# A change to a kernel

A Trainium2 kernel in raw Bass. Each change is traced through the code before it is run; then its result is given, and at the end why.

## The inputs

From the reference program:

~~~python
D_MODEL = 1024
BATCH = 1
SEQ = 1024
DEPTH = 2
EPS = 1e-6
Q_BLOCK = 128
HEAD_DIM = 64
MIX_WIDTH = D_MODEL
A_V = 2 * HEAD_DIM
A_WIDTH = MIX_WIDTH // 2
A_HEADS = A_WIDTH // A_V
B_WINDOWS = (2, 4, 8, 16)
B_GROUPS = len(B_WINDOWS)
B_WIDTH = MIX_WIDTH - A_WIDTH
B_GROUP_DIM = B_WIDTH // B_GROUPS
EVEN_IN = 2 * (2 * A_HEADS * HEAD_DIM) + A_WIDTH + B_WIDTH
C_WIDTH = MIX_WIDTH // 2
CONV_W = 3
D_WIDTH = MIX_WIDTH - C_WIDTH
D_HEADS = D_WIDTH // HEAD_DIM
D_BRANCHES = ((128, 1), (512, 4), (2048, 16))
ODD_IN = 3 * C_WIDTH + 3 * D_WIDTH
D_FF = -(-8 * D_MODEL // (3 * 256)) * 256
N_EVEN = (DEPTH + 1) // 2
N_ODD = DEPTH // 2
kernel_name = "hybrid_diffattn_pool_shortconv_dilated"
_drawn_inputs = setup_inputs
def setup_inputs(seed: int = 0) -> dict:
    key = jax.random.key(seed)
    ks = jax.random.split(key, 24)
    f32 = jnp.float32
    def nrm(k, shape, scale):
        return jax.random.normal(k, shape, f32) * scale
    return {
        "x": nrm(ks[0], (BATCH, SEQ, D_MODEL), 1.0),
        "norm_mix": 1.0 + nrm(ks[1], (DEPTH, D_MODEL), 0.05),
        "norm_ffn": 1.0 + nrm(ks[2], (DEPTH, D_MODEL), 0.05),
        "ev_w_in": nrm(ks[3], (N_EVEN, D_MODEL, EVEN_IN), D_MODEL ** -0.5),
        "ev_w_out": nrm(ks[4], (N_EVEN, MIX_WIDTH, D_MODEL), MIX_WIDTH ** -0.5),
        "ev_q_gain": 1.0 + nrm(ks[5], (N_EVEN, HEAD_DIM), 0.05),
        "ev_k_gain": 1.0 + nrm(ks[6], (N_EVEN, HEAD_DIM), 0.05),
        "ev_lambda_q1": nrm(ks[7], (N_EVEN, HEAD_DIM), 0.1),
        "ev_lambda_k1": nrm(ks[8], (N_EVEN, HEAD_DIM), 0.1),
        "ev_lambda_q2": nrm(ks[9], (N_EVEN, HEAD_DIM), 0.1),
        "ev_lambda_k2": nrm(ks[10], (N_EVEN, HEAD_DIM), 0.1),
        "ev_subln_gain": 1.0 + nrm(ks[11], (N_EVEN, A_V), 0.05),
        "ev_pool_w": nrm(ks[12], (N_EVEN, B_GROUPS, B_GROUP_DIM, B_GROUP_DIM), B_GROUP_DIM ** -0.5),
        "ev_pool_scale": 1.0 + nrm(ks[13], (N_EVEN, B_WIDTH), 0.1),
        "od_w_in": nrm(ks[14], (N_ODD, D_MODEL, ODD_IN), D_MODEL ** -0.5),
        "od_w_out": nrm(ks[15], (N_ODD, MIX_WIDTH, D_MODEL), MIX_WIDTH ** -0.5),
        "od_conv_w": nrm(ks[16], (N_ODD, CONV_W, C_WIDTH), CONV_W ** -0.5),
        "od_q_gain": 1.0 + nrm(ks[17], (N_ODD, HEAD_DIM), 0.05),
        "od_k_gain": 1.0 + nrm(ks[18], (N_ODD, HEAD_DIM), 0.05),
        "ffn_w_gate": nrm(ks[19], (DEPTH, D_MODEL, D_FF), D_MODEL ** -0.5),
        "ffn_w_up": nrm(ks[20], (DEPTH, D_MODEL, D_FF), D_MODEL ** -0.5),
        "ffn_w_down": nrm(ks[21], (DEPTH, D_FF, D_MODEL), D_FF ** -0.5),
    }
def setup_inputs(seed=0):
    import zlib
    import numpy as np
    out = dict(_drawn_inputs(seed))
    spreads = {}
    factors = {'ev_lambda_k1': 170.816,
     'ev_lambda_q2': 6.904,
     'ev_lambda_k2': 8.0,
     'od_q_gain': 8.0,
     'od_k_gain': 8.0,
     'ev_lambda_q1': 64.0}
    for name, (base, spread) in spreads.items():
        noise = np.random.default_rng([zlib.crc32(name.encode()), seed]).standard_normal(out[name].shape)
        drawn = base * np.exp(spread * noise) if base else spread * noise
        out[name] = __import__('jax').numpy.asarray(drawn.astype(out[name].dtype))
    for name, factor in factors.items():
        out[name] = (out[name] * factor).astype(out[name].dtype)
    return out
~~~

## The kernel

This version passes the check below. Parts that the changes do not touch are left out, as marked.

~~~python
from contextlib import ExitStack
import numpy as np
import concourse.bass as bass
from concourse import mybir
F32 = mybir.dt.float32
F32R = mybir.dt.float32r
BF16 = mybir.dt.bfloat16
ALU = mybir.AluOpType
ACT = mybir.ActivationFunctionType
AX_X = mybir.AxisListType.X
P = 128
TOK = 1024
D = 1024
NT = TOK // P
KC = D // P
HALF = 512
FF = 2816
FC = FF // P
FG = FC // 2
EPS = 1e-6
MASKED = -1.0e30
HD = 64
UNITS = 4
POOL_W = (2, 4, 8, 16)
BRANCHES = ((128, 1), (512, 4), (2048, 16))
LAMBDA_INIT = 0.2
# ... lines 27 to 40 left out
    small = np.concatenate([slopes.reshape(-1), inv.reshape(-1)]).astype(np.float32)
# ... lines 42 to 44 left out
        self.eng, self.sem, self.n, self.reg = eng, sem, 0, 0
    def did(self, ins):
        ins.then_inc(self.sem, 1)
        self.n += 1
    def wait(self):
        self.eng.wait_ge(self.sem, self.reg + self.n if not isinstance(self.reg, int) else self.n)
# ... lines 51 to 53 left out
def trunk(nc, a, out):
    ctx = ExitStack()
    with ctx:
        base = (nc.sbuf_base + 31) // 32 * 32
        names = {}
        def at(name, shape, dt, offset):
            size = int(np.prod(shape[1:])) * (2 if dt == BF16 else 4)
            names[name] = (offset, size)
            return nc.alloc_sbuf_tensor_at(name, shape, dt, offset=base + offset)
        KB = 1024
        oX, oHH, oHL = 0, 32 * KB, 64 * KB
# ... lines 65 to 67 left out
        X = at("X", [P, NT, D], F32, oX)
        HH = at("HH", [P, KC, TOK], F32R, oHH)
        HL = at("HL", [P, KC, TOK], F32R, oHL)
# ... lines 71 to 74 left out
        Y = at("Y", [P, NT, HALF], F32, oA)
# ... lines 76 to 80 left out
        U = at("U", [P, 4, TOK], F32, oB)
# ... lines 82 to 86 left out
        V = at("V", [P, NT, HALF], F32, oV)
        RG = at("RG", [P, 2, KC, P], F32, oRG)
        SQ = [at(f"SQ{b}", [P, HALF], F32, oRG + 2 * KB * b) for b in range(2)]
        QN = [at(f"QN{b}", [P, HALF], F32, oRG + 4 * KB + 2 * KB * b) for b in range(2)]
        QST = [at(f"QST{m}", [P, TOK], F32R, oRG + 4 * KB * m) for m in range(2)]
# ... lines 92 to 98 left out
        DIST = at("DIST", [P, TOK], F32, oT)
        MASK = at("MASK", [P, TOK], F32, oT + 4 * KB)
        GB = at("GB", [P, D], F32, oK)
        JUNK = at("JUNK", [P, D], BF16, oK + 4 * KB)
        PW = at("PW", [P, 4, P], F32, oK + 4 * KB)
        IDN = at("IDN", [P, P], F32, oK + 6 * KB)
        so = [oK + 6 * KB + 512]
        def small(name, n):
            t = at(name, [P, n], F32, so[0])
            so[0] += (4 * n + 31) // 32 * 32
            return t
        K1 = [[at(f"K1{b}{m}", [P, TOK], F32R, oHH + 16 * KB * b + 4 * KB * m) for m in range(2)] for b in range(2)]
        K2 = [[at(f"K2{b}{m}", [P, TOK], F32R, oHH + 16 * KB * b + 8 * KB + 4 * KB * m) for m in range(2)] for b in range(2)]
# ... lines 112 to 118 stand in the diff
        RST = small("RST", NT)
        QSS = small("QSS", 2 * 8)
        QMS = small("QMS", 2 * 8)
# ... lines 122 to 128 stand in the diff
        SCB = small("SCB", 2)
        YSS = small("YSS", 32)
        YRS = small("YRS", 32)
        LM = small("LM", 6)
        LV = at("LV", [P, 4, HD], F32, oB)
        LJ = at("LJ", [P, HD], F32, oB + 2 * KB)
        assert base + so[0] <= nc.sbuf_top, (base + so[0], nc.sbuf_top)
        PS = ctx.enter_context(nc.psum_tensor("PS", [P, 8 * HALF], F32))
        def bank(b, n=1):
            return PS[:, b * HALF:(b + n) * HALF]
        def sem(name):
            return ctx.enter_context(nc.semaphore(name))
        def sems(name, n=2):
            return [sem(f"{name}{i}") for i in range(n)]
        X_PARTS = ((0, 1), (1, 2), (2, 4), (4, 8))
        X_PART = [q for q, (t0, t1) in enumerate(X_PARTS) for _t in range(t0, t1)]
        x_in = sems("x_in", 4)
        const_in = sem("const_in")
        lam_in = sem("lam_in")
        gain_in = sems("gain_in", 4)
        consts_ok = sem("consts_ok")
        lam_sum, lam_exp = sem("lam_sum"), sem("lam_exp")
        idn_ok = sem("idn_ok")
        sq_done = sem("sq_done")
# ... lines 153 to 155 left out
        tp_done = sem("tp_done")
        hh_done = sem("hh_done")
        ht_done = sem("ht_done")
        wv_raw, wv_hi, wv_lo = sems("wv_raw"), sem("wv_hi"), sem("wv_lo")
        v_pe, v_out = sem("v_pe"), sem("v_out")
# ... lines 161 to 163 left out
        uc_done = sem("uc_done")
        wq_raw = [sems("wq_raw0"), sems("wq_raw1")]
        wq_hi, wq_lo, wq_pe = sem("wq_hi"), sem("wq_lo"), sems("wq_pe")
        qk_pe, qk_sq, qk_ms, qk_rs, qk_n, qk_tp = (sem(n) for n in ("qk_pe", "qk_sq", "qk_ms", "qk_rs", "qk_n", "qk_tp"))
        bank_free = sems("bank_free")
# ... lines 169 to 174 stand in the diff
        c_ok = sem("c_ok")
        t_pe = [sems("t_peA"), sems("t_peB")]
        t_ea = [sems("t_eaA"), sems("t_eaB")]
        t_ed = [sems("t_edA"), sems("t_edB")]
        o_pe = [sems("o_peA"), sems("o_peB")]
# ... lines 180 to 186 stand in the diff
        gu_raw, w_hi, w_lo, gu_pe = sems("gu_raw"), sems("w_hi"), sems("w_lo"), sems("gu_pe")
        silu_ok, mul_ok, hid_hi, hid_lo = sems("silu_ok"), sems("mul_ok"), sems("hid_hi"), sems("hid_lo")
        wd_raw, wd_hi, wd_lo = sems("wd_raw"), sems("wd_hi"), sems("wd_lo")
        fd_pe, fd_add = sems("fd_pe"), sems("fd_add")
        dve_seq = sem("dve_seq")
        att_seq = sems("att_seq")
        out_done = sem("out_done")
        waited = sem("waited")
# ... lines 195 to 198 left out
        QK_COL = (0, 1536)
        JOBS = ([1536 + P * j for j in range(4)],
# ... lines 201 to 213 stand in the diff
            return QK[own, row, c0:c1], dst[own, c0:c1], dst[other, c0:c1]
        TURNS = [(m, i, c) for i in range(NT) for m in range(2) for c in range(i // 4 + 1)]
        def turn_bank(L, m, i, c):
            return bank(4 + c) if L == 0 else bank(4 + TURNS.index((m, i, c)) % 3)
        def weighed(L, m, i):
            return bank(6 + i % 2)[:, 0:P] if L == 0 else bank(7)[:, 0:HD]
        def norm_banks(n, t):
            b = 2 * (t % 2) + (4 if n % 2 == 1 and t >= NT - 2 else 0)
            return bank(b, 2)
# ... lines 223 to 231 left out
        def _(sp):
# ... lines 233 to 240 left out
            for L in range(2):
# ... lines 242 to 261 left out
                for s in range(2):
                    for q in range(4):
# ... lines 264 to 266 left out
                        col = QK_COL[L] + HALF * s
                        sp.dma_start(RQ[r % 2][:], wi[:, 2 * q:2 * q + 2, col:col + HALF]).then_inc(wq_raw[L][r % 2], 16)
# ... lines 269 to 290 stand in the diff
                wdv = a["ffn_w_down"][L].rearrange("(g r p) n -> g p r n", r=2, p=P)
                def load_gu(c):
                    sp.dma_start(RG[:, 0], wgv[:, :, bass.ds(c * P, P)]).then_inc(gu_raw[L], 16)
                    sp.dma_start(RG[:, 1], wuv[:, :, bass.ds(c * P, P)]).then_inc(gu_raw[L], 16)
                def load_gu_next(c):
                    sp.wait_ge(w_lo[L], c)
                    load_gu(c)
# ... lines 298 to 305 stand in the diff
                    sp.dma_start(RD[:], wo[OUT_ORDER[L][g]]).then_inc(wo_raw[L], 16)
                load_gu_next(1)
# ... lines 308 to 326 left out
            for t in range(NT):
                sp.wait_ge(fd_add[1], 4 + (FG - 1) * OUT_BANKS + 2 * t + 2)
                sp.dma_start(ov[:, t, :], X[:, t, :]).then_inc(out_done, 16)
            sp.wait_ge(out_done, 16 * NT)
        @block.gpsimd
# ... lines 332 to 338 stand in the diff
                for t in range(NT):
                    pool.wait_ge(ms_done, NT * n + t + 1)
                    nc.gpsimd.tensor_tensor(RST[:, t:t + 1], MSQ[:, t:t + 1], EXPO[:, 0:1], ALU.pow).then_inc(rs_done, 1)
            for L in range(2):
                norm_power(2 * L)
                with pool.Fori(0, NT) as i:
                    for b in range(2):
                        pool.wait_ge(qk_ms, 2 * NT * L + 2 * i + b + 1)
                        nc.gpsimd.tensor_tensor(QRS[:, 8 * b:8 * b + 8], QMS[:, 8 * b:8 * b + 8], EXPO[:, 0:8],
                                                ALU.pow).then_inc(qk_rs, 1)
# ... lines 349 to 362 stand in the diff
            def mm3(dst, lh, ll, rh, rl, first, last):
                pe.matmul(dst, lh, rh, start=first, stop=False)
                pe.matmul(dst, lh, rl, start=False, stop=False)
                return pe.matmul(dst, ll, rh, start=False, stop=last)
            def columns(wh, wl, b0, halves=(0, 1), ks=range(KC)):
                for n in halves:
                    for k in ks:
                        ts = slice(HALF * n, HALF * n + HALF)
                        last = mm3(bank(b0 + n), wh[:, k, :], wl[:, k, :], HH[:, k, ts], HL[:, k, ts], k == 0, k == KC - 1)
                return last
            def norm_transpose(n, t):
# ... lines 374 to 378 left out
                src = (T0, T1)[t % 2]
                for k in range(KC):
                    last = pe.transpose(norm_banks(n, t)[:, P * k:P * k + P], src[:, P * k:P * k + P], IDN[:])
# ... lines 382 to 427 left out
            def weigh(L, m, u, g, h, i):
# ... lines 429 to 431 left out
                if L == 0:
                    pe.wait_ge(o_ok[0][0], g + i + 1)
                else:
                    pe.wait_ge(o_ok[1 - m][1], g + i + 2 + m)
                w, off = (P, u * P) if L == 0 else (HD, u * P + HD * m)
                for j in range(i + 1):
                    last = pe.matmul(weighed(L, m, i), PT[m][:, P * j:P * j + P], V[:, j, bass.ds(off, w)],
                                     start=(j == 0), stop=(j == i))
                last.then_inc(o_pe[m][L], 1)
            for L in range(2):
                for f in ja_free[L] + [s_mx[0][L], s_mx[1][L]]:
                    pe.sem_inc(f, 1)
                for f in (t_pe[0][L], t_pe[1][L], o_ok[0][L], o_ok[1][L]):
                    pe.sem_inc(f, 2)
# ... lines 446 to 452 stand in the diff
                        if t < NT:
                            norm_transpose(0, t)
                        if t >= 2:
                            value_tile(0, t - 2)
                else:
# ... lines 458 to 460 left out
                    for t in range(NT + 2):
                        if t < NT:
                            down_tile(HIDh, HIDl, 0, WOh, WOl, t, (FG - 1) * OUT_BANKS, fd_pe[0], fd_add[0])
                        if t == NT:
                            pe.wait_ge(fd_add[0], 4 + FG * OUT_BANKS)
# ... lines 466 to 480 left out
                with pe.Fori(0, 2) as s:
                    def qk_turn(t):
                        pe.wait_ge(qk_n, 2 * NT * L + NT * s + t + 1)
                        for j in range(4):
                            last = pe.transpose(bank(t)[:, P * j:P * j + P], QN[t % 2][:, P * j:P * j + P], IDN[:])
                        last.then_inc(qk_tp, 1)
                    for q in range(4):
                        pe.wait_ge(wq_lo, 8 * L + 4 * s + q + 1)
                        for t in range(NT):
                            if q == 0:
                                pe.wait_ge(bank_free[L], NT * s + t + 1)
# ... lines 492 to 494 left out
                            for r in range(2):
                                last = mm3(bank(t), HH[:, 2 * q + r, ts], HL[:, 2 * q + r, ts], WQh[q % 2][:, r, :], WQl[q % 2][:, r, :],
                                           q == 0 and r == 0, q == 3 and r == 1)
                            if q == 3:
                                last.then_inc(qk_pe, 1)
                                if t >= 4:
                                    qk_turn(t - 4)
                        if q < 3:
# ... lines 503 to 514 stand in the diff
                        score(L, 1, b, g, 0)
                        if L == 0:
                            score(0, 0, b, g, 1)
# ... lines 518 to 523 stand in the diff
                                if i > 0:
                                    weigh(L, 0, u, g, h, i - 1)
# ... lines 526 to 528 left out
                            else:
# ... lines 530 to 534 left out
                                if i < NT - 1:
                                    score(L, 1, b, g, i + 1)
# ... lines 537 to 573 stand in the diff
                    if g == 3:
# ... lines 575 to 582 stand in the diff
                def gate_up(c, p, b=0):
# ... lines 584 to 586 left out
                def down_half(grp, s, s_mod):
# ... lines 588 to 591 left out
                    for t in range(4 * (s_mod % 2), 4 * (s_mod % 2) + 4):
                        down_tile(HIDh, HIDl, 2 * (s_mod // 2 % 2), wh, wl, t, grp * OUT_BANKS, fd_pe[L], fd_add[L])
# ... lines 594 to 620 left out
        def _(act):
# ... lines 622 to 625 left out
            def copy(dst, src, **kw):
                return nc.scalar.activation(dst, src, ACT.Copy, **kw)
# ... lines 628 to 661 left out
            for L in range(2):
# ... lines 663 to 684 left out
                for j in range(jobs):
# ... lines 686 to 688 left out
                    if L == 0:
                        if j > 0:
                            act.wait_ge(uc_done, j)
                        copy(T0[:], PS[:, 1024 * (j % 2):1024 * (j % 2) + 1024]).then_inc(ja_free[0][j % 2], 1)
                    elif j % 3 == 0:
                        if j > 0:
                            act.wait_ge(ja_free[1][1], 1 + j // 3)
                        copy(T0[:], bank(0, 2)).then_inc(ja_free[1][0], 1)
# ... lines 697 to 699 left out
                def qk_out(s, t):
                    act.wait_ge(qk_tp, 2 * NT * L + NT * s + t + 1)
# ... lines 702 to 707 stand in the diff
                        split_qk(L, r)
                    for t in range(NT):
# ... lines 710 to 712 left out
                        nc.scalar.activation(SQ[t % 2][:], bank(t), ACT.Square).then_inc(qk_sq, 1)
                        if t >= 5:
                            qk_out(s, t - 5)
                    if s == 0:
# ... lines 717 to 728 stand in the diff
                        following = (1 - b, 2 if b else 2 * it + 1)
                        def expo(m, i):
                            act.wait_ge(s_mx[m][L], g + i + 2)
                            c = m + 2 * (i % 2)
                            pr = PR[m][i % 2][:, 0:P * (i + 1)]
                            nc.scalar.activation(pr, pr, ACT.Exp, bias=NMX[:, c:c + 1], scale=-1.0,
                                                 accum_out=DEN[:, c:c + 1]).then_inc(s_ex[m][L], 1)
                        def turned(m, i):
                            act.wait_ge(t_pe[m][L], g + i + 3)
                            w = P * (i + 1) if L == 0 else min(HALF, P * (i + 1))
                            src = PS[:, 4 * HALF:4 * HALF + w] if L == 0 else turn_bank(1, m, i, 0)[:, 0:w]
                            copy(PT[m][:, 0:w], src).then_inc(t_ea[m][L], 1)
# ... lines 741 to 746 stand in the diff
                        for i in range(NT):
                            if L == 0:
# ... lines 749 to 753 left out
                                if i > 0:
# ... lines 755 to 761 stand in the diff
                                    expo(0, i + 1)
                                turned(1, i)
                                if i < NT - 1:
# ... lines 765 to 781 stand in the diff
                    copy(HH[:, (0, 4)[L] + j, :], PS[:, 1024 * (j % 2):1024 * (j % 2) + 1024], **kw).then_inc(yt_hi, 1)
                def split_o(g):
                    act.wait_ge(wo_raw[L], 16 * (g + 1))
                    if g == 0:
# ... lines 786 to 825 stand in the diff
                def split_gu(c, p):
# ... lines 827 to 829 left out
                    elif isinstance(c, int) and c == 1:
                        act.wait_ge(od_pe[L], 3 * OUT_BANKS)
                    else:
                        act.wait_ge(gu_pe[L], c - 1)
                    copy(WGh[p][:], RG[:]).then_inc(w_hi[L], 1)
                def split_d(g):
                    act.wait_ge(wd_raw[L], 16 * g + 16)
                    last = isinstance(g, int) and g == FG - 1
# ... lines 838 to 879 left out
        def _(dve):
            seq = Tally(dve, dve_seq)
            v = nc.vector
            def low(dst, src, hi):
                return v.tensor_tensor(dst, src, hi.bitcast(F32), ALU.subtract)
# ... lines 885 to 891 stand in the diff
                    v.tensor_tensor_reduce(out=LJ[:], in0=LV[:, 2 * j, :], in1=LV[:, 2 * j + 1, :], scale=1.0, scalar=0.0,
                                           op0=ALU.mult, op1=ALU.add, accum_out=LM[:, j:j + 1]).then_inc(lam_sum, 1)
                    dve.wait_ge(lam_sum, j + 1)
            def norm_mean(n, t):
                dve.wait_ge(sq_done, NT * n + t + 1)
                v.tensor_scalar(MSQ[:, t:t + 1], SSQ[:, t:t + 1], 1.0 / D, EPS, ALU.mult, ALU.add).then_inc(ms_done, 1)
# ... lines 898 to 921 left out
            def add(done, added, n, t, h):
                dve.wait_ge(done, n + 1)
                xs = X[:, t, HALF * h:HALF * h + HALF]
                v.tensor_tensor(xs, bank(4 + h + 2 * (t % 2)), xs, ALU.add).then_inc(added, 1)
            for L in range(2):
# ... lines 927 to 997 left out
                def qk_apply(s, t):
# ... lines 999 to 1002 left out
                    if L == 0:
                        dst = QN[b][:].rearrange("p (h m d) -> p m h d", m=2, d=HD)
                        src = bank(t).rearrange("p (m h d) -> p m h d", m=2, d=HD)
                        by = QRS[:, 8 * b:8 * b + 8].rearrange("p (m h o) -> p m h o", m=2, o=1).broadcast_to([P, 2, 4, HD])
                    else:
                        dst = QN[b][:].rearrange("p (g d) -> p g d", d=HD)
                        src = bank(t).rearrange("p (g d) -> p g d", d=HD)
                        by = QRS[:, 8 * b:8 * b + 8].rearrange("p (g o) -> p g o", o=1).broadcast_to([P, 8, HD])
                    v.tensor_tensor(dst, src, by, ALU.mult).then_inc(qk_n, 1)
                for s in range(2):
# ... lines 1013 to 1017 left out
                            qk_apply(s, t - 1)
# ... lines 1019 to 1036 stand in the diff
                before = att.n
                with dve.Fori(0, 2) as it:
                    att.reg = per_iter * it
                    for b in range(2):
                        u = 2 * it + b
                        g, h4 = 16 * it + 8 * b, 8 * it + 4 * b
                        def biased(m, i):
# ... lines 1044 to 1047 left out
                            table = BIAS[m if L else b][:, P * (7 - i):TOK]
                            v.tensor_tensor_reduce(out=PR[m][i % 2][:, 0:keys], in0=PS[:, 1024 * m:1024 * m + keys], in1=table,
                                                   scale=-1.0, scalar=3.0e38, op0=ALU.add, op1=ALU.min,
                                                   accum_out=NMX[:, c:c + 1]).then_inc(s_mx[m][L], 1)
# ... lines 1052 to 1108 left out
                def y_lo(j):
                    dve.wait_ge(yt_hi, 4 * L + j + 1)
                    src, c = PS[:, 1024 * (j % 2):1024 * (j % 2) + 1024], (0, 4)[L] + j
                    if L == 0:
                        v.scalar_tensor_tensor(out=HL[:, c, :], in0=src, scalar=SUBG[:, 0:1], in1=HH[:, c, :].bitcast(F32),
                                               op0=ALU.mult, op1=ALU.subtract).then_inc(yt_lo, 1)
                    else:
                        low(HL[:, c, :], src, HH[:, c, :]).then_inc(yt_lo, 1)
                def split_o(g):
# ... lines 1118 to 1162 stand in the diff
                def split_gu(c, p):
                    dve.wait_ge(w_hi[L], c + 1)
                    low(WGl[p][:], RG[:], WGh[p][:]).then_inc(w_lo[L], 1)
                def split_d(g):
                    dve.wait_ge(wd_hi[L], g + 1)
                    wh, wl = (WOh, WOl) if isinstance(g, int) and g == FG - 1 else (WDh, WDl)
                    low(wl[:], RD[:], wh[:]).then_inc(wd_lo[L], 1)
# ... lines 1170 to 1227 left out
    scale = np.asarray(inputs["ev_pool_scale"])[0].reshape(4, P).T
# ... lines 1229 to 1233 left out
    tables, small = shape_constants()
# ... lines 1235 to 1242 left out
~~~

## The check

Each version is built for the chip and then run in the instruction-level simulator with its race detector on. The run must end, and the outputs must be finite and agree with the reference within bounds. A version can fail by a data race, a semaphore race, a deadlock, NaN or inf, wrong values, a read of memory that it has not written, or a refusal by the build. The simulator fills memory that was never written with NaN and refuses most reads of bytes that still belong to an earlier tile. The race detector takes semaphore waits and drains, with what follows from them, as order. Queue order serves between TensorE's matmuls and transposes, except in the row-tile case below; on another engine it does not order a compute instruction's write after an earlier compute instruction's read, whatever the distance. It also counts as data races, when nothing orders them, two engines on one PSUM bank and 32-partition quadrant, reads included; two matmuls from different row tiles of one tiling mode into one bank and quadrant; and two Pool instructions in which different Q7 cores both read or both write the same 16 partitions, the cores being counted from each operand's start partition. A wait on an engine's compute instruction covers its earlier compute instructions. Most reads of SBUF or PSUM bytes last written under another tensor's name are refused, padding included.

## Change 1, to the kernel above

~~~diff
--- before.py
+++ after.py
@@ -112,7 +112,7 @@
         BIAS = [at(f"BIAS{m}", [P, TOK], F32, oHL + 4 * KB * m) for m in range(2)]
         PT = [at(f"PT{m}", [P, TOK], F32, oHL + 8 * KB + 4 * KB * m) for m in range(2)]
         PR = [[at(f"PR{m}{b}", [P, TOK], F32, oHL + 16 * KB + 8 * KB * m + 4 * KB * b) for b in range(2)] for m in range(2)]
-        YSQ = at("YSQ", [P, NT, HALF], F32, oHH)
+        YJ = at("YJ", [P, P], F32, oHL + 12 * KB)
         SM = small("SM", 16 + 64)
         SSQ = small("SSQ", NT)
         MSQ = small("MSQ", NT)
@@ -122,7 +122,8 @@
         QRS = small("QRS", 2 * 8)
         COLS = small("COLS", 21)
         GQ, CW, PSC, SUBG = COLS[:, 0:4], COLS[:, 4:16], COLS[:, 16:20], COLS[:, 20:21]
-        EXPO = small("EXPO", 32)
+        EXPO = small("EXPO", 8)
+        EPSP = small("EPSP", 8)
         NMX = small("NMX", 4)
         DEN = small("DEN", 4)
         RDN = small("RDN", 4)
@@ -169,6 +170,7 @@
         tab_in = sem("tab_in")
         stack_hi, stack_lo = sem("stack_hi"), sem("stack_lo")
         staged = sems("staged")
+        staged_rest = sem("staged_rest")
         s_pe = [sems("s_peA"), sems("s_peB")]
         s_mx = [sems("s_mxA"), sems("s_mxB")]
         s_ex = [sems("s_exA"), sems("s_exB")]
@@ -180,7 +182,7 @@
         o_ok = [sems("o_okA"), sems("o_okB")]
         y_sq, y_ms, y_rs, y_ok = sem("y_sq"), sem("y_ms"), sem("y_rs"), sem("y_ok")
         yt_pe, yt_hi, yt_lo = sem("yt_pe"), sem("yt_hi"), sem("yt_lo")
-        pw_in, mx_pe = sem("pw_in"), sem("mx_pe")
+        pw_in, mx_pe, mix_ok = sem("pw_in"), sem("mx_pe"), sem("mix_ok")
         uh_hi, uh_lo = sems("uh_hi"), sems("uh_lo")
         wo_raw, wo_hi, wo_lo = sems("wo_raw"), sem("wo_hi"), sem("wo_lo")
         od_pe, od_add = sems("od_pe"), sems("od_add")
@@ -201,13 +203,18 @@
                 [o + P * j for j in range(4) for o in (512, 1024, 0)])
         OUT_ORDER = ((2, 3, 0, 1), (0, 1, 2, 3))
         OUT_BANKS = 2 * NT
-        STACKS = 6
         STACK = [(K1, 0, 0, TOK), (K1, 1, 0, TOK)] + [(QST, m, c0, c1) for c0, c1 in ((0, 256), (256, TOK)) for m in range(2)]
+        STACK0 = [(into, m, c0, c1) for into, c0, c1 in ((K1, 0, HALF), (QST, 0, HALF), (K1, HALF, TOK), (QST, HALF, TOK))
+                  for m in range(2)]
+        STACKS = len(STACK)
+        LAYER_STACKS = len(STACK0) + UNITS * STACKS
+        def stacks_before(L, u):
+            return LAYER_STACKS * L + len(STACK0) - STACKS + STACKS * u
         def halves(m):
             rows = (slice(0, HD), slice(HD, P))
             return rows[m], rows[1 - m]
         def stack(step, b, u):
-            into, m, c0, c1 = STACK[step]
+            into, m, c0, c1 = step
             own, other = halves(m)
             dst = into[b][m] if into is K1 else into[m]
             row = UNITS + u if into is K1 else u
@@ -269,22 +276,25 @@
                 sp.wait_ge(uc_done, 4) if L == 0 else sp.wait_ge(ja_free[1][2], 1 + 4)
                 sp.dma_start(DIST[:], a["tables"][0]).then_inc(tab_in, 16)
                 sp.dma_start(MASK[:], a["tables"][1 + L]).then_inc(tab_in, 16)
+                if L == 0:
+                    sp.wait_ge(sq_done, NT)
+                    sp.dma_start(PW[:], a["ev_pool_w"][0].rearrange("g c d -> c g d")).then_inc(pw_in, 16)
                 sp.wait_ge(hn_done, NT * (2 * L) + NT)
                 gain(2 * L + 1)
                 wo = w_out[L][0].rearrange("(g r p) n -> g p r n", r=2, p=P)
                 sp.wait_ge(wq_lo, 8 * L + 8)
                 sp.dma_start(RD[:], wo[OUT_ORDER[L][0]]).then_inc(wo_raw[L], 16)
-                for u in range(UNITS):
-                    sp.wait_ge(stack_lo, STACKS * (5 * L + u) + 2)
+                parts = [(0, LAYER_STACKS * L + 2, 0, HALF), (0, LAYER_STACKS * L + 6, HALF, TOK)]
+                parts += [(u, stacks_before(L, u) + 2, 0, TOK) for u in range(1, UNITS)]
+                for u, steps, c0, c1 in parts:
+                    sp.wait_ge(stack_lo, steps)
+                    signal = staged_rest if c0 else staged[u % 2]
                     for m in range(2):
                         own, other = halves(m)
-                        k1, k2 = K1[u % 2][m].bitcast(F32), K2[u % 2][m].bitcast(F32)
-                        sp.dma_start(k2[other, :], k1[own, :]).then_inc(staged[u % 2], 16)
-                        sp.dma_start(k2[own, :], k1[other, :]).then_inc(staged[u % 2], 16)
-                sp.wait_ge(stack_lo, STACKS * 5 * (L + 1))
-                if L == 0:
-                    sp.wait_ge(qk_tp, 2 * NT)
-                    sp.dma_start(PW[:], a["ev_pool_w"][0].rearrange("g c d -> c g d")).then_inc(pw_in, 16)
+                        k1, k2 = (k[u % 2][m].bitcast(F32)[:, c0:c1] for k in (K1, K2))
+                        sp.dma_start(k2[other, :], k1[own, :]).then_inc(signal, 16)
+                        sp.dma_start(k2[own, :], k1[other, :]).then_inc(signal, 16)
+                sp.wait_ge(stack_lo, LAYER_STACKS * (L + 1))
                 sp.wait_ge(s_pe[1][L], 8 * UNITS)
                 wgv = a["ffn_w_gate"][L].rearrange("(k p) n -> p k n", p=P)
                 wuv = a["ffn_w_up"][L].rearrange("(k p) n -> p k n", p=P)
@@ -298,8 +308,6 @@
                 def load_wd(g):
                     sp.wait_ge(wd_lo[L], g)
                     sp.dma_start(RD[:], wdv[bass.ds(g, 1)].rearrange("o p r n -> p (o r) n")).then_inc(wd_raw[L], 16)
-                if L == 0:
-                    sp.wait_ge(mx_pe, 8)
                 load_gu(0)
                 for g in range(1, 4):
                     sp.wait_ge(wo_lo, 4 * L + g)
@@ -332,7 +340,8 @@
         def _(pool):
             nc.gpsimd.memset(IDN[:], 0.0).then_inc(idn_ok, 1)
             nc.gpsimd.memset(EXPO[:], -0.5).then_inc(idn_ok, 1)
-            pool.wait_ge(idn_ok, 2)
+            nc.gpsimd.memset(EPSP[:], P * EPS).then_inc(idn_ok, 1)
+            pool.wait_ge(idn_ok, 3)
             nc.gpsimd.affine_select(out=IDN[:], in_=IDN[:], compare_op=ALU.not_equal, fill=1.0, base=0,
                                     pattern=[[-1, P]], channel_multiplier=1).then_inc(idn_ok, 1)
             def norm_power(n):
@@ -349,14 +358,20 @@
                 with pool.Fori(0, 2) as it:
                     for b in range(2):
                         for k in range(STACKS):
-                            n = STACKS * (5 * L + 2 * it + b + 1) + k
-                            src, hi, lo = stack(k, 1 - b, 2 if b else 2 * it + 1)
+                            n = stacks_before(L, 2 * it + b + 1) + k
+                            src, hi, lo = stack(STACK[k], 1 - b, 2 if b else 2 * it + 1)
                             pool.wait_ge(stack_hi, n + 1)
                             pool.wait_ge(stack_lo, n)
                             nc.gpsimd.tensor_tensor(lo, src, hi.bitcast(F32), ALU.subtract).then_inc(stack_lo, 1)
-                if L == 0:
-                    pool.wait_ge(y_ms, 1)
-                    nc.gpsimd.tensor_tensor(YRS[:], YSS[:], EXPO[:], ALU.pow).then_inc(y_rs, 1)
+                        if L == 0:
+                            g = 16 * it + 8 * b
+                            sums = YSS[:, bass.ds(g, NT)]
+                            pool.wait_ge(y_sq, g + NT)
+                            pool.wait_ge(stack_lo, n + 1)
+                            nc.gpsimd.tensor_tensor(sums, sums, EPSP[:], ALU.add).then_inc(y_ms, 1)
+                            pool.wait_ge(y_ms, 2 * it + b + 1)
+                            nc.gpsimd.tensor_tensor(YRS[:, bass.ds(g, NT)], sums, EXPO[:, 0:NT], ALU.pow).then_inc(y_rs, 1)
+                            pool.wait_ge(y_rs, 2 * it + b + 1)
                 norm_power(2 * L + 1)
         @block.tensor
         def _(pe):
@@ -446,7 +461,7 @@
                 for f in (od_add[L], fd_add[L]):
                     pe.sem_inc(f, 4)
                 pe.sem_inc(bank_free[L], NT)
-            pe.wait_ge(idn_ok, 3)
+            pe.wait_ge(idn_ok, 4)
             for L in range(2):
                 if L == 0:
                     for t in range(NT + 2):
@@ -503,12 +518,21 @@
                             last.then_inc(wq_pe[L], 1)
                     for t in range(4, NT):
                         qk_turn(t)
+                if L == 0:
+                    pe.wait_ge(pw_in, 16)
+                    pe.wait_ge(uc_done, 4)
+                    for c in range(4):
+                        pe.wait_ge(bank_free[0], 8 + NT + 2 * c + 2)
+                        for n in range(2):
+                            last = pe.matmul(bank(2 * c + n), PW[:, c, :], U[:, c, HALF * n:HALF * n + HALF], start=True, stop=True)
+                        last.then_inc(mx_pe, 1)
+                    pe.wait_ge(mix_ok, 4)
                 pe.wait_ge(bank_free[L], 8 + 2 * NT)
                 with pe.Fori(0, 2) as it:
                     for b in range(2):
                         u = 2 * it + b
                         g, h = 16 * it + 8 * b, 8 * it + 4 * b
-                        stacks = STACKS * (5 * L + 2 * it + b)
+                        stacks = stacks_before(L, 2 * it + b)
                         pe.wait_ge(staged[b], 64 * (2 * L + it) + 64)
                         pe.wait_ge(stack_lo, stacks + 4)
                         score(L, 0, b, g, 0)
@@ -518,6 +542,8 @@
                         for i in range(NT):
                             if i == 0:
                                 pe.wait_ge(stack_lo, stacks + STACKS)
+                                if b == 0:
+                                    pe.wait_ge(staged_rest, 64 * L + 64)
                             if L == 0:
                                 if i < NT - 1:
                                     score(L, 1, b, g, i + 1)
@@ -537,37 +563,30 @@
                                 turn(L, 1, g, h, i)
                                 weigh(L, 0, u, g, h, i)
                         weigh(L, L, u, g, h, NT - 1)
-                if L == 0:
-                    pe.wait_ge(pw_in, 16)
-                    pe.wait_ge(uc_done, 4)
-                    pe.wait_ge(s_mx[1][0], 1 + 8 * UNITS)
-                    for c in range(4):
-                        for n in range(2):
-                            if c >= 2:
-                                pe.wait_ge(uh_lo[0], c - 1)
-                            pe.matmul(bank(2 * (c % 2) + n), PW[:, c, :], U[:, c, HALF * n:HALF * n + HALF],
-                                      start=True, stop=True).then_inc(mx_pe, 1)
                 def turn_y(j):
                     if L == 0:
                         pe.wait_ge(y_ok, NT)
-                        pe.wait_ge(uh_lo[0], 3 + j % 2)
                     else:
                         pe.wait_ge(o_ok[0][1], 2 + 8 * UNITS)
                         pe.wait_ge(o_ok[1][1], 2 + 8 * UNITS)
                     if j >= 2:
                         pe.wait_ge(yt_lo, 4 * L + j - 1)
+                    else:
+                        pe.wait_ge(s_mx[j][L], 1 + 8 * UNITS)
                     for t in range(NT):
                         last = pe.transpose(PS[:, 1024 * (j % 2) + P * t:1024 * (j % 2) + P * t + P], Y[:, t, P * j:P * j + P], IDN[:])
                     last.then_inc(yt_pe, 1)
                 if L == 1:
-                    for j in range(4):
-                        turn_y(j)
-                pe.wait_ge(uh_lo[L], 4)
+                    turn_y(0)
+                    turn_y(1)
+                pe.wait_ge(uh_lo[L], 2)
                 for m in range(L + 1):
                     pe.wait_ge(o_ok[m][L], 2 + 8 * UNITS)
                 for g in range(4):
                     pair = OUT_ORDER[L][g]
                     pe.wait_ge(wo_lo, 4 * L + g + 1)
+                    if g == 1:
+                        pe.wait_ge(uh_lo[L], 4)
                     if g == 2:
                         pe.wait_ge(yt_lo, 4 * L + 4)
                     n = 2 * L + 1
@@ -575,8 +594,8 @@
                         pe.wait_ge(yt_lo, 4 * L + 4)
                     for t in range(NT):
                         down_tile(HH, HL, 2 * pair, *OUT_W[g % 2], t, g * OUT_BANKS, od_pe[L], od_add[L])
-                        if L == 0 and g == 0 and t % 2 == 1:
-                            turn_y(t // 2)
+                        if g == 0 and t in ((1, 3, 5, 7), (3, 7))[L]:
+                            turn_y(t // 2 if L == 0 else 2 + t // 4)
                         if g == 3 and t >= 2:
                             norm_transpose(n, t - 2)
                 n = 2 * L + 1
@@ -702,6 +721,9 @@
                     dst = QK[:, 4 * s:4 * s + 4, P * t:P * t + P]
                     c = 2 * L + s
                     copy(dst, bank(t).rearrange("p (j c) -> p j c", c=P), scale=GQ[:, c:c + 1]).then_inc(bank_free[L], 1)
+                def stack_high(step, b, u):
+                    src, hi, _lo = stack(step, b, u)
+                    copy(hi, src).then_inc(stack_hi, 1)
                 act.wait_ge(consts_ok, 3)
                 for s in range(2):
                     for r in ((2, 3, 4), (6, 7))[s]:
@@ -717,12 +739,16 @@
                         split_qk(L, 5)
                     for t in range(NT - 5, NT):
                         qk_out(s, t)
-                def stack_high(k, b, u):
-                    src, hi, _lo = stack(k, b, u)
-                    copy(hi, src).then_inc(stack_hi, 1)
+                        if s == 1 and t in (4, 5):
+                            act.wait_ge(bank_free[L], 8 + NT + 4)
+                            stack_high(STACK0[t - 4], 0, 0)
                 act.wait_ge(bank_free[L], 8 + 2 * NT)
-                for k in range(STACKS):
-                    stack_high(k, 0, 0)
+                for step in STACK0[2:]:
+                    stack_high(step, 0, 0)
+                if L == 0:
+                    for c in (0, 2):
+                        act.wait_ge(mx_pe, c + 1)
+                        copy(U[:, c, :], bank(2 * c, 2), scale=PSC[:, c:c + 1]).then_inc(mix_ok, 1)
                 with act.Fori(0, 2) as it:
                     for b in range(2):
                         g = 16 * it + 8 * b
@@ -741,6 +767,9 @@
                         def scaled(i):
                             act.wait_ge(o_pe[0][0], g + i + 1)
                             c = 2 * (i % 2)
+                            act.wait_ge(o_ok[0][0], g + i + 2)
+                            nc.scalar.activation(YJ[:], weighed(0, 0, i), ACT.Square, scale=RDN[:, c:c + 1],
+                                                 accum_out=YSS[:, bass.ds(g + i, 1)]).then_inc(y_sq, 1)
                             copy(Y[:, i, bass.ds((2 * it + b) * P, P)], weighed(0, 0, i), scale=RDN[:, c:c + 1]).then_inc(o_ok[0][0], 1)
                         expo(0, 0)
                         expo(1, 0)
@@ -755,7 +784,7 @@
                                     scaled(i - 1)
                                 if i == NT - 2:
                                     for k in (2, 3):
-                                        stack_high(k, *following)
+                                        stack_high(STACK[k], *following)
                             else:
                                 turned(0, i)
                                 if i < NT - 1:
@@ -765,17 +794,17 @@
                                     expo(1, i + 1)
                                 if i == NT - 2:
                                     for k in (2, 3):
-                                        stack_high(k, *following)
+                                        stack_high(STACK[k], *following)
                             if i in (2, 3):
-                                stack_high(i - 2, *following)
+                                stack_high(STACK[i - 2], *following)
                         if L == 0:
                             turned(0, NT - 1)
                         for k in (4, 5):
-                            stack_high(k, *following)
+                            stack_high(STACK[k], *following)
                         if L == 0:
                             scaled(NT - 1)
-                act.wait_ge(stack_hi, STACKS * 5 * (L + 1))
-                act.wait_ge(stack_lo, STACKS * 5 * (L + 1))
+                act.wait_ge(stack_hi, LAYER_STACKS * (L + 1))
+                act.wait_ge(stack_lo, LAYER_STACKS * (L + 1))
                 def y_hi(j):
                     act.wait_ge(yt_pe, 4 * L + j + 1)
                     kw = dict(scale=SUBG[:, 0:1]) if L == 0 else {}
@@ -786,40 +815,28 @@
                         for m in range(L + 1):
                             act.wait_ge(o_pe[m][L], 8 * UNITS)
                     elif g == 1:
-                        if L == 0:
-                            act.wait_ge(mx_pe, 8)
-                        else:
-                            act.wait_ge(uh_lo[1], 4)
+                        act.wait_ge(uh_lo[L], 4)
                     else:
                         act.wait_ge(od_pe[L], (g - 1) * OUT_BANKS)
                     copy(OUT_W[g % 2][0][:], RD[:]).then_inc(wo_hi, 1)
-                if L == 0:
-                    for t in range(NT):
-                        act.wait_ge(o_ok[0][0], 2 + 8 * UNITS)
-                        nc.scalar.activation(YSQ[:, t, :], Y[:, t, :], ACT.Square).then_inc(y_sq, 1)
-                    for c in range(4):
-                        act.wait_ge(mx_pe, 2 * c + 2)
-                        if c == 0:
-                            act.wait_ge(c_ok, 8 * UNITS)
-                            act.wait_ge(o_pe[0][0], 8 * UNITS)
-                            act.wait_ge(const_in, 32)
-                        copy(HH[:, 4 + c, :], PS[:, 1024 * (c % 2):1024 * (c % 2) + 1024], scale=PSC[:, c:c + 1]).then_inc(uh_hi[0], 1)
-                    split_o(0)
-                    act.wait_ge(y_ms, 1)
-                    act.wait_ge(y_ok, NT)
-                    act.wait_ge(consts_ok, 3)
-                    for j in range(4):
-                        y_hi(j)
-                        if j == 1:
-                            split_o(1)
-                else:
-                    act.wait_ge(o_ok[1][1], 2 + 8 * UNITS)
-                    split_o(0)
-                    for c in range(4):
-                        copy(HH[:, c, :], U[:, c, :]).then_inc(uh_hi[1], 1)
-                    for j in range(4):
-                        y_hi(j)
-                    split_o(1)
+                def u_hi(c):
+                    copy(HH[:, (4, 0)[L] + c, :], U[:, c, :]).then_inc(uh_hi[L], 1)
+                if L == 0:
+                    act.wait_ge(mix_ok, 4)
+                split_o(0)
+                u_hi(0)
+                u_hi(1)
+                if L == 0:
+                    u_hi(2)
+                    u_hi(3)
+                y_hi(0)
+                y_hi(1)
+                if L == 1:
+                    u_hi(2)
+                    u_hi(3)
+                split_o(1)
+                y_hi(2)
+                y_hi(3)
                 for g in range(2, 4):
                     split_o(g)
                 n = 2 * L + 1
@@ -885,7 +902,7 @@
             dve.wait_ge(const_in, 32)
             v.tensor_scalar(GQ[:, 0:1], GQ[:, 0:1], HD ** -0.5, None, ALU.mult).then_inc(consts_ok, 1)
             v.tensor_scalar(GQ[:, 2:3], GQ[:, 2:3], HD ** -0.5, None, ALU.mult).then_inc(consts_ok, 1)
-            v.tensor_scalar(SUBG, SUBG, 1.0 - LAMBDA_INIT, None, ALU.mult).then_inc(consts_ok, 1)
+            v.tensor_scalar(SUBG, SUBG, (1.0 - LAMBDA_INIT) * P ** 0.5, None, ALU.mult).then_inc(consts_ok, 1)
             def lambda_sums():
                 dve.wait_ge(lam_in, 64)
                 for j in range(2):
@@ -1019,18 +1036,22 @@
                     if s == 0:
                         split_qk(L, 5)
                     qk_apply(s, NT - 1)
-                dve.wait_ge(tab_in, 32 * L + 32)
                 dve.wait_ge(qk_pe, 2 * NT * L + 2 * NT)
-                for k in range(STACKS):
-                    src, hi, lo = stack(k, 0, 0)
-                    dve.wait_ge(stack_hi, STACKS * 5 * L + k + 1)
+                for k, step in enumerate(STACK0):
+                    src, hi, lo = stack(step, 0, 0)
+                    dve.wait_ge(stack_hi, LAYER_STACKS * L + k + 1)
                     if k > 0:
-                        dve.wait_ge(stack_lo, STACKS * 5 * L + k)
+                        dve.wait_ge(stack_lo, LAYER_STACKS * L + k)
                     v.tensor_tensor(lo, src, hi.bitcast(F32), ALU.subtract).then_inc(stack_lo, 1)
+                if L == 0:
+                    for c in (1, 3):
+                        dve.wait_ge(mx_pe, c + 1)
+                        v.tensor_scalar(U[:, c, :], bank(2 * c, 2), PSC[:, c:c + 1], None, ALU.mult).then_inc(mix_ok, 1)
                 att = Tally(dve, att_seq[L])
                 def bias(m, b, hd):
                     att.did(v.scalar_tensor_tensor(out=BIAS[m if L else b][:], in0=DIST[:], scalar=SM[:, bass.ds(hd + 8 * L, 1)],
                                                    in1=MASK[:], op0=ALU.mult, op1=ALU.add))
+                dve.wait_ge(tab_in, 32 * L + 32)
                 for m in range(L + 1):
                     bias(m, 0, m)
                 per_iter = 2 * (1 + 8 * 2) if L == 0 else 2 * (2 + 16)
@@ -1118,45 +1139,53 @@
                     dve.wait_ge(wo_hi, 4 * L + g + 1)
                     low(OUT_W[g % 2][1][:], RD[:], OUT_W[g % 2][0][:]).then_inc(wo_lo, 1)
                 n = 2 * L + 1
-                if L == 0:
-                    for t in range(NT):
-                        dve.wait_ge(y_sq, t + 1)
-                        seq.did(v.tensor_reduce(YSS[:, 4 * t:4 * t + 4], YSQ[:, t, :].rearrange("p (h d) -> p h d", d=P),
-                                                AX_X, ALU.add))
-                    seq.wait()
-                    v.tensor_scalar(YSS[:], YSS[:], 1.0 / P, EPS, ALU.mult, ALU.add).then_inc(y_ms, 1)
-                    for c in range(4):
-                        dve.wait_ge(uh_hi[0], c + 1)
-                        v.scalar_tensor_tensor(out=HL[:, 4 + c, :], in0=PS[:, 1024 * (c % 2):1024 * (c % 2) + 1024],
-                                               scalar=PSC[:, c:c + 1], in1=HH[:, 4 + c, :].bitcast(F32),
-                                               op0=ALU.mult, op1=ALU.subtract).then_inc(uh_lo[0], 1)
-                    split_o(0)
-                    dve.wait_ge(y_rs, 1)
+                def u_lo(c):
+                    at_c = (4, 0)[L] + c
+                    dve.wait_ge(uh_hi[L], c + 1)
+                    low(HL[:, at_c, :], U[:, c, :], HH[:, at_c, :]).then_inc(uh_lo[L], 1)
+                def add_tiles(t0, t1):
+                    for t in range(t0, t1):
+                        for h in range(2):
+                            add(od_pe[L], od_add[L], 2 * t + h, t, h)
+                if L == 0:
+                    dve.wait_ge(mix_ok, 4)
+                split_o(0)
+                u_lo(0)
+                u_lo(1)
+                if L == 0:
+                    dve.wait_ge(y_rs, UNITS)
+                    dve.wait_ge(o_ok[0][0], 2 + 8 * UNITS)
                     for t in range(NT):
                         ys = Y[:, t, :].rearrange("p (h d) -> p h d", d=P)
-                        by = YRS[:, 4 * t:4 * t + 4].rearrange("p (h o) -> p h o", o=1).broadcast_to([P, 4, P])
+                        by = YRS[:].rearrange("p (h t) -> p h t", t=NT)[:, :, t:t + 1].broadcast_to([P, 4, P])
                         v.tensor_tensor(ys, ys, by, ALU.mult).then_inc(y_ok, 1)
-                    for j in range(4):
-                        for t in range(2 * j, 2 * j + 2):
-                            for h in range(2):
-                                add(od_pe[0], od_add[0], 2 * t + h, t, h)
-                        y_lo(j)
-                        if j == 1:
-                            split_o(1)
-                    first = 1
+                    u_lo(2)
+                    add_tiles(0, 2)
+                    y_lo(0)
+                    u_lo(3)
+                    add_tiles(2, 4)
+                    y_lo(1)
+                    split_o(1)
+                    add_tiles(4, 6)
+                    y_lo(2)
+                    add_tiles(6, 8)
+                    y_lo(3)
                 else:
-                    split_o(0)
-                    for c in range(4):
-                        dve.wait_ge(uh_hi[1], c + 1)
-                        low(HL[:, c, :], U[:, c, :], HH[:, c, :]).then_inc(uh_lo[1], 1)
-                    for j in range(4):
-                        y_lo(j)
+                    y_lo(0)
+                    y_lo(1)
+                    add_tiles(0, 1)
+                    u_lo(2)
+                    add_tiles(1, 2)
+                    u_lo(3)
+                    add_tiles(2, 4)
                     split_o(1)
-                    first = 0
-                for g in range(first, 3):
-                    if g > 0:
-                        split_o(g + 1)
-                        dve.wait_ge(od_add[L], 4 + g * OUT_BANKS)
+                    y_lo(2)
+                    add_tiles(4, 8)
+                    y_lo(3)
+                n = 2 * L + 1
+                for g in range(1, 3):
+                    split_o(g + 1)
+                    dve.wait_ge(od_add[L], 4 + g * OUT_BANKS)
                     for t in range(NT):
                         for h in range(2):
                             add(od_pe[L], od_add[L], g * OUT_BANKS + 2 * t + h, t, h)
~~~

### Trace

1. The hunks in order:
- YJ replaces YSQ, at oHL+12K.
- EXPO shrinks to 8 columns and EPSP is new.
- `staged_rest` and `mix_ok` are new.
- STACK0 has eight half-width steps and counts are renumbered.
- SP loads PW early, stages unit 0's K2 in two parts, and loses an `mx_pe` wait.
- Pool gains the EPSP memset and, per unit, an add and a pow on YSS/YRS.
- PE moves the mix matmuls before attention, into banks 0-7, and rearranges `turn_y`.
- ACT stacks early, copies mix chunks, squares in `scaled`, and has a new tail.
- DVE scales SUBG by sqrt(P), runs STACK0, does two mix chunks, and has a new tail.

2. Stack counts. `LAYER_STACKS` is 8+4*6 = 32, and `stacks_before(L,u)` = 32L+2+6u. Pool's first n is 8 (u+1=1), right after DVE's eight steps. Its last is 26+5 = 31, so the layer ends at 32, the value ACT and SP await. For unit 0 PE waits 6, then 8. Six steps are K1 first half, QST first half and K1 second half, which is enough for the early scores of query blocks 0 and 1. Eight adds the QST remainder. Unit 1 waits 12 and 14. The counts agree.

3. K2 staging. Part one waits `stack_lo` 2, copies columns 0:512 and gives `staged[0]` 64. Part two waits 6 and gives `staged_rest` 64. PE waits `staged[0]` at 64, 128, 192 and 256, and `staged_rest` at 64L+64 before `score(...,1,...,i+1)` in the loop. Could unit 2's stacks overwrite K1[0] while part two still reads it? ACT writes them in unit 1, after chains through unit 0's scores, which followed the `staged_rest` wait. Closed.

4. Early `stack_high(STACK0[0])` at s=1, t=4 writes K1[0][0], the bytes of HH chunk 0. Is PE still reading HH? `qk_out(1,4)` waited for the transpose of tile 4, and `qk_turn(4)` is issued after every q=3 matmul. A wait on it covers those. The source needs K columns 0:512: `bank_free` 8+8+4 = 20 is four tiles of s=1. QST, which overlaps SQ and QN, is still written only after 24. DVE's lows follow `qk_pe` 16 and `stack_hi`.

5. PW overlaps JUNK, both 2 KB at oK+4K. The load waits `sq_done` NT, the eight squares of norm 0. The next norm's squares come on ACT after `mix_ok` 4, which includes DVE's wait on `mx_pe` 4, so PW's reads are done. PW is written whole under its own name. SP can reach the load: the last waits before it are `uc_done` and `sq_done`. Any other JUNK user would be in omitted lines.

6. Mix. For c=0 PE waits `bank_free` 18, tiles 0 and 1 of s=1 evacuated; c=3 waits 24. That chain also runs through DVE's `qk_apply`, after its U writes. ACT takes chunks 0 and 2 after `mx_pe` 1 and 3, DVE takes 1 and 3 after 2 and 4. Each overwrites only a U chunk whose matmuls are done, and the bank pairs differ. Does a first score hit a bank being read? `pe.wait_ge(mix_ok, 4)` precedes attention. Two engines increment `mix_ok`, but every wait asks for the total of four. PSC is visible to ACT through `consts_ok` 3. Output is fp32 in SBUF from PSUM, with one PSUM tensor input: legal.

7. `scaled(i)`. It waits `o_pe` g+i+1 and `o_ok` g+i+2. `o_ok` starts at 2 and its own earlier copies supply g+i, so the wait cannot stick, and it orders YJ rewrites. Square computes (RDN*w)^2 and its sum lands in YSS column g+i. YJ shares bytes with PT[1]. Does layer 0 use PT[1]? `turned(1, i)` sits in the layer 1 branch, and layer 0 weighs m=0 only. Layer 1 writes PT[1] before reading it. The following copy increments `o_ok`, so PE's bank reuse waits for both reads. Whoever guards RDN rewriting through that increment covers Square too.

8. Pool normalisation. Unit 0 waits `y_sq` 8, unit 3 waits 32. Add, `y_ms` wait, pow, `y_rs` wait are each ordered and stay on the same partitions. Does waiting for `y_sq` block anyone? ACT's stack highs for the following unit come before `scaled(NT-1)`, and Pool's lows for it precede the wait, so the next unit's PE wait is already fed. Arithmetic: (sum+P*EPS)^-0.5 times sqrt(P) equals (sum/P+EPS)^-0.5. The view `(h t)` matches column 8u+i. `idn_ok` becomes three memsets plus one select, and PE waits 4.

9. Layer 0 tail. ACT's `split_o(0)` waits `o_pe` 32, after which K1, K2 and PR are dead to PE, and `stack_lo` 32 closes the stack writers; `u_hi` then fills HH 4-7. DVE's lows write HL 4-7 after `uh_hi`. Y scaling waits `y_rs` 4 and `o_ok` 34. `turn_y(0)` and `turn_y(1)` wait `s_mx[j]` 33, the last DVE reads of banks 0-1 and 2-3; projection tiles use 4-7, freed by `o_ok` and the final weigh's own inputs.

10. Deadlock in that tail? PE tiles 0 and 1 need `uh_lo` 2 and `wo_lo` 1, then `turn_y(0)` needs `y_ok` 8. DVE reaches these without PE's tail. DVE then adds tiles 0 and 1 and does `y_lo(0)`, `u_lo(3)`. ACT has done `u_hi(3)` before `y_hi(0)`. Tiles 2 and 3 follow, `turn_y(1)`, `y_hi(1)`, then `split_o(1)` with `uh_lo` 4 already coming. `turn_y(2)` after tile 5 needs `yt_lo` 1. The last, `turn_y(3)`, needs 2. It advances.

11. Layer 1 tail. PE turns 0 and 1 first, then 2 after t=3 and 3 after t=7. DVE: lows 0,1, y 0,1, tile 0, u 2, tile 1, u 3, tiles 2-3, `split_o(1)`, y 2, tiles 4-7, y 3. ACT does `u_hi(2)`, `u_hi(3)` before `split_o(1)`, so `uh_lo` 4 arrives. The removed `o_ok[1][1]` wait on ACT is replaced for its reads of U by `o_pe`, whose chain passes through later DVE instructions. Each group-0 tile is added once, and the loop resumes at g=1.

12. SP's removed `mx_pe` wait before `load_gu(0)`: RG overlaps QST, and `s_pe[1][L]` 32 covers the last scores. Mix matmuls are earlier still.

13. No fault is found in the printed lines. The riskiest new access is ACT's write of K1[0] over HH before the s=1 evacuation finishes; `act.wait_ge(qk_tp, ...)` for tile 4 closes it. The remaining doubt is the overlays in omitted lines. A pass is forecast.

Verdict before the run: it passes the check (chance of passing: 82 in 100).

### Result

The version passed the check.

## Why change 1 passed

A near version failed with a data race:

~~~text
RaceCondition: Serialization hazard (Pool instruction with Q7 core 4 writing SBUF partitions 64-79 then Pool instruction with Q7 core 0 writing SBUF partitions 64-79): the earlier instruction is Pool instruction #49 and engine Pool is only synchronized with Pool instructions through #48 when the current instruction issues; two Q7 cores both reading, or both writing, the same 16 SBUF partitions at the same time can corrupt data and hang the Pool engine (seen on trn2 hardware). Make the Pool engine wait for the earlier instruction's completion before it issues the current one.
Earlier instruction:
[cut]
~~~

From that version to this one:

~~~diff
--- before.py
+++ after.py
@@ -363,6 +363,4 @@
                             pool.wait_ge(stack_hi, n + 1)
                             pool.wait_ge(stack_lo, n)
-                            if L == 0 and k == 0:
-                                pool.wait_ge(y_rs, 2 * it + b) if b else None
                             nc.gpsimd.tensor_tensor(lo, src, hi.bitcast(F32), ALU.subtract).then_inc(stack_lo, 1)
                         if L == 0:
@@ -374,4 +372,5 @@
                             pool.wait_ge(y_ms, 2 * it + b + 1)
                             nc.gpsimd.tensor_tensor(YRS[:, bass.ds(g, NT)], sums, EXPO[:, 0:NT], ALU.pow).then_inc(y_rs, 1)
+                            pool.wait_ge(y_rs, 2 * it + b + 1)
                 norm_power(2 * L + 1)
         @block.tensor
~~~

The easiest place to break is Pool's new add and pow between the stack subtractions. The pow writes `YRS` over 128 partitions from partition 0, so its core 4 writes 64-79. The next Pool instruction is the following unit's step `(K1, 0, 0, TOK)`. `stack` returns `dst[other, c0:c1]` as its low half, rows 64-127 for m = 0, so core 0 writes 64-79. The buffers differ, but the rule, stated by the check and the message, counts partitions by core.

`pool.wait_ge(y_rs, 2 * it + b + 1)` after the pow makes Pool wait for its completion before the next subtraction. The near version waited only under `if b`. That covered the pow at b = 0, but at b = 1 the loop returned to b = 0 with no wait on the pow. The subtraction's waits on `stack_hi` and `stack_lo` say nothing about it. The message's "through #48" fits: the add is covered by the `y_ms` wait, the pow is not. That #49 is the pow is likely, since the message does not name it.

On the other side, `pool.wait_ge(stack_lo, n + 1)` separates step 5, which reads from partition 64, from the add, which reads from partition 0.

The trace in hindsight. The forecast was right, but the trace only partly reached the reason. Step 8 decided it: it lists the "y_rs wait" and finds add and pow on the same partitions. It never compares the pow with the subtraction after it, whose output starts at partition 64, nor the add with step 5 before it. Step 13 ranks the K1[0] write over HH as riskiest; the near version failed elsewhere.

Step 5 (other `JUNK` users), step 7 ("Whoever guards RDN rewriting") and step 11 (the `o_pe` chain to U) rest on left-out lines. The pass settles these doubts for the simulator only; a chip run is not run.

To carry over. When full-height Pool instructions are put between Pool instructions whose operands start at partition 64, check each adjacent pair, the loop's back edge included, for a completion wait, even where the buffers differ.
